# A change to a kernel

A Trainium2 kernel in Tile. Each change is traced through the code before it is run; then its result is given, and at the end why.

## The reference

~~~python
import math
import jax, jax.numpy as jnp
from jax import lax
import numpy as np
D_MODEL = 1024
BATCH = 1
SEQ = 512
DEPTH = 2
HEAD_DIM = 64
N_HEADS_DSWA = 8
DSWA_GROUPS = ((128, 1), (512, 4), (2048, 16))
N_HEADS_DIFF = 4
DIFF_VDIM = 2 * HEAD_DIM
WIDTH_DSWA = N_HEADS_DSWA * HEAD_DIM
WIDTH_DIFF = N_HEADS_DIFF * DIFF_VDIM
MIX_WIDTH = WIDTH_DSWA + WIDTH_DIFF
IN_SPLITS = (WIDTH_DSWA,) * 4 + (WIDTH_DIFF,) * 4
IN_COLS = sum(IN_SPLITS)
ROPE_THETA = 500000.0
ROPE_DIM = HEAD_DIM // 4
PLE_DIM = 256
Q_BLOCK = 128
RMS_EPS = 1e-6
SUBLN_EPS = 1e-5
kernel_name = "hymba_dswa_diffattn_ple"
def rmsnorm(x, g, eps=RMS_EPS):
    xf = x.astype(jnp.float32)
    y = xf * lax.rsqrt(jnp.mean(xf * xf, axis=-1, keepdims=True) + eps)
    return (y * g.astype(jnp.float32)).astype(x.dtype)
def rope_partial(x, pos):
    half = ROPE_DIM // 2
    inv = jnp.power(ROPE_THETA, -jnp.arange(half, dtype=jnp.float32) * (2.0 / ROPE_DIM))
    ang = pos.astype(jnp.float32)[:, None] * inv[None, :]
    cos, sin = jnp.cos(ang), jnp.sin(ang)
    xr = x[..., :ROPE_DIM].astype(jnp.float32)
    x1, x2 = xr[..., :half], xr[..., half:]
    rot = jnp.concatenate([x1 * cos - x2 * sin, x2 * cos + x1 * sin], axis=-1).astype(x.dtype)
    return jnp.concatenate([rot, x[..., ROPE_DIM:]], axis=-1)
def dilated_window_group(q, k, v, window, dilation):
    b, h, s, dh = q.shape
    w = window // dilation
    unit = w * dilation
    sp = -(-s // unit) * unit
    L = sp // dilation
    nb = L // w
    def to_blocks(t):
        t = jnp.pad(t, ((0, 0), (0, 0), (0, sp - s), (0, 0)))
        t = t.reshape(b, h, L, dilation, dh).swapaxes(2, 3)
        return t.reshape(b, h, dilation, nb, w, dh)
    def with_prev(t):
        prev = jnp.pad(t[:, :, :, :-1], ((0, 0), (0, 0), (0, 0), (1, 0), (0, 0), (0, 0)))
        return jnp.concatenate([prev, t], axis=4)
    qb = to_blocks(q)
    kc = with_prev(to_blocks(k))
    vc = with_prev(to_blocks(v))
    sc = jnp.einsum('bhrnqd,bhrnkd->bhrnqk', qb, kc).astype(jnp.float32) * (dh ** -0.5)
    i = jnp.arange(w)[:, None]
    j = jnp.arange(2 * w)[None, :]
    dist = w + i - j
    band = (dist >= 0) & (dist <= w)
    mask = band[None] & ((jnp.arange(nb)[:, None, None] > 0) | (j >= w)[None])
    sc = jnp.where(mask, sc, -jnp.inf)
    m = jnp.max(sc, axis=-1, keepdims=True)
    e = jnp.exp(sc - m)
    den = jnp.sum(e, axis=-1)
    o = jnp.einsum('bhrnqk,bhrnkd->bhrnqd', e, vc.astype(jnp.float32)) / den[..., None]
    lse = m[..., 0] + jnp.log(den)
    def from_blocks(t):
        rest = t.shape[5:]
        t = t.reshape((b, h, dilation, L) + rest).swapaxes(2, 3)
        return t.reshape((b, h, sp) + rest)[:, :, :s]
    return from_blocks(o), from_blocks(lse)
def dilated_attention(q, k, v):
    outs, lses = [], []
    for window, dilation in DSWA_GROUPS:
        o, lse = dilated_window_group(q, k, v, window, dilation)
        outs.append(o)
        lses.append(lse)
    wts = jax.nn.softmax(jnp.stack(lses, axis=0), axis=0)
    return jnp.sum(wts[..., None] * jnp.stack(outs, axis=0), axis=0).astype(q.dtype)
def diff_attention(q, k, v, lam, lambda_init, subln_gain):
    b, h, _, s, dh = q.shape
    nq = s // Q_BLOCK
    qb = q.reshape(b, h, 2, nq, Q_BLOCK, dh).transpose(3, 0, 1, 2, 4, 5)
    kpos = jnp.arange(s)
    def block(args):
        qblk, idx = args
        qpos = idx * Q_BLOCK + jnp.arange(Q_BLOCK)
        sc = jnp.einsum('bhcqd,bhckd->bhcqk', qblk, k).astype(jnp.float32) * (dh ** -0.5)
        causal = kpos[None, :] <= qpos[:, None]
        pr = jax.nn.softmax(jnp.where(causal, sc, -jnp.inf), axis=-1)
        a = pr[:, :, 0] - lam * pr[:, :, 1]
        return jnp.einsum('bhqk,bhkd->bhqd', a.astype(v.dtype), v)
    o = lax.map(block, (qb, jnp.arange(nq)))
    o = o.transpose(1, 2, 0, 3, 4).reshape(b, h, s, DIFF_VDIM)
    return rmsnorm(o, subln_gain, SUBLN_EPS) * (1.0 - lambda_init)
def hybrid_layer(h, p_i, layer_idx, norm_gain, w_in, w_out, lq1, lk1, lq2, lk2,
                 subln_gain, ple_norm_gain, w_ple_gate, w_ple):
    b, s, _ = h.shape
    pos = jnp.arange(s)
    u = rmsnorm(h, norm_gain) @ w_in
    qa, ka, va, ga, qd, kd, vd, gd = jnp.split(u, list(np.cumsum(IN_SPLITS)[:-1]), axis=-1)
    def heads_a(t):
        return t.reshape(b, s, N_HEADS_DSWA, HEAD_DIM).transpose(0, 2, 1, 3)
    qa_h = rope_partial(heads_a(qa), pos)
    ka_h = rope_partial(heads_a(ka), pos)
    oa = dilated_attention(qa_h, ka_h, heads_a(va))
    oa = oa.transpose(0, 2, 1, 3).reshape(b, s, WIDTH_DSWA)
    def heads_b(t):
        return t.reshape(b, s, N_HEADS_DIFF, 2, HEAD_DIM).transpose(0, 2, 3, 1, 4)
    qd_h = rope_partial(heads_b(qd), pos)
    kd_h = rope_partial(heads_b(kd), pos)
    vd_h = vd.reshape(b, s, N_HEADS_DIFF, DIFF_VDIM).transpose(0, 2, 1, 3)
    lambda_init = 0.8 - 0.6 * math.exp(-0.3 * layer_idx)
    lam = (jnp.exp(jnp.sum(lq1.astype(jnp.float32) * lk1.astype(jnp.float32)))
           - jnp.exp(jnp.sum(lq2.astype(jnp.float32) * lk2.astype(jnp.float32)))
           + lambda_init)
    od = diff_attention(qd_h, kd_h, vd_h, lam, lambda_init, subln_gain)
    od = od.transpose(0, 2, 1, 3).reshape(b, s, WIDTH_DIFF)
    y = jnp.concatenate([oa * jax.nn.silu(ga), od * jax.nn.silu(gd)], axis=-1) @ w_out
    h = h + y
    gate = jax.nn.sigmoid(rmsnorm(h, ple_norm_gain) @ w_ple_gate)
    return h + (p_i @ w_ple) * gate
def setup_inputs(seed: int = 0) -> dict:
    key = jax.random.key(seed)
    ks = jax.random.split(key, 16)
    f32 = jnp.float32
    nrm = lambda k, shape, scale: jax.random.normal(k, shape, f32) * scale
    return {
        "x": nrm(ks[0], (BATCH, SEQ, D_MODEL), 1.0),
        "p": nrm(ks[1], (DEPTH, BATCH, SEQ, PLE_DIM), 1.0),
        "attn_norm_gain": 1.0 + nrm(ks[2], (DEPTH, D_MODEL), 0.02),
        "w_in": nrm(ks[3], (DEPTH, D_MODEL, IN_COLS), D_MODEL ** -0.5),
        "w_out": nrm(ks[4], (DEPTH, MIX_WIDTH, D_MODEL), MIX_WIDTH ** -0.5),
        "lambda_q1": nrm(ks[5], (DEPTH, HEAD_DIM), 0.1),
        "lambda_k1": nrm(ks[6], (DEPTH, HEAD_DIM), 0.1),
        "lambda_q2": nrm(ks[7], (DEPTH, HEAD_DIM), 0.1),
        "lambda_k2": nrm(ks[8], (DEPTH, HEAD_DIM), 0.1),
        "subln_gain": 1.0 + nrm(ks[9], (DEPTH, DIFF_VDIM), 0.02),
        "ple_norm_gain": 1.0 + nrm(ks[10], (DEPTH, D_MODEL), 0.02),
        "w_ple_gate": nrm(ks[11], (DEPTH, D_MODEL, D_MODEL), D_MODEL ** -0.5),
        "w_ple": nrm(ks[12], (DEPTH, PLE_DIM, D_MODEL), 0.5 * PLE_DIM ** -0.5),
        "final_norm_gain": 1.0 + nrm(ks[13], (D_MODEL,), 0.02),
    }
def reference(x, p, attn_norm_gain, w_in, w_out, lambda_q1, lambda_k1, lambda_q2,
              lambda_k2, subln_gain, ple_norm_gain, w_ple_gate, w_ple, final_norm_gain):
    h = x
    for i in range(DEPTH):
        h = hybrid_layer(h, p[i], i, attn_norm_gain[i], w_in[i], w_out[i],
                         lambda_q1[i], lambda_k1[i], lambda_q2[i], lambda_k2[i],
                         subln_gain[i], ple_norm_gain[i], w_ple_gate[i], w_ple[i])
    return rmsnorm(h, final_norm_gain)
_drawn_inputs = setup_inputs
def setup_inputs(seed=0):
    import zlib
    import numpy as np
    out = dict(_drawn_inputs(seed))
    spreads = {}
    factors = {'attn_norm_gain': 3.275,
     'subln_gain': 6.817,
     'ple_norm_gain': 8.0,
     'final_norm_gain': 2.745}
    for name, (base, spread) in spreads.items():
        noise = np.random.default_rng([zlib.crc32(name.encode()), seed]).standard_normal(out[name].shape)
        drawn = base * np.exp(spread * noise) if base else spread * noise
        out[name] = __import__('jax').numpy.asarray(drawn.astype(out[name].dtype))
    for name, factor in factors.items():
        out[name] = (out[name] * factor).astype(out[name].dtype)
    return out
~~~

## The kernel

This version passes the check below. Parts that the changes do not touch are left out, as marked.

~~~python
import bisect
import math
import numpy as np
import concourse.bass as bass
from concourse import mybir
from concourse.masks import make_identity
F32 = mybir.dt.float32
F32R = mybir.dt.float32r
AF = mybir.ActivationFunctionType
OP = mybir.AluOpType
PSUM = bass.MemoryType.PSUM
DRAM = bass.MemoryType.DRAM
D = 1024
S = 512
DEPTH = 2
HD = 64
PLE = 256
T = S // 128
KB = D // 128
ROPE_THETA = 500000.0
ROPE_DIM = 16
NEG = -1.0e30
EPS = 1e-6
SUB_EPS = 1e-5
QOFF = [0, 128, 384, 768]
UNITS = 48
def const_tables():
    half = ROPE_DIM // 2
    inv = np.power(np.float32(ROPE_THETA),
                   -np.arange(half, dtype=np.float32) * np.float32(2.0 / ROPE_DIM)).astype(np.float32)
    ang = (np.arange(S, dtype=np.float32)[:, None] * inv[None, :]).astype(np.float32)
    cos, sin = np.cos(ang).T, np.sin(ang).T
    c = np.ones((128, S), np.float32)
    s = np.zeros((128, S), np.float32)
    for h in (0, 64):
        c[h:h + half] = cos
        c[h + half:h + ROPE_DIM] = cos
        s[h:h + half] = -sin
        s[h + half:h + ROPE_DIM] = sin
    r = np.arange(128)[:, None]
    k = np.arange(512)[None, :]
    dist = 384 + r - k
    mult = (((dist >= 0) & (dist <= 128)).astype(np.int64) + ((dist >= 0) & (dist % 4 == 0))
            + ((dist >= 0) & (dist % 16 == 0)))
    ma = np.where(mult > 0, 8.0 * np.log(np.maximum(mult, 1)), NEG).astype(np.float32)
    md = np.where(dist >= 0, 0.0, NEG).astype(np.float32)
    return np.ascontiguousarray(np.stack([c, s, ma, md], axis=1))
class Plan:
    def __init__(self):
        self.pieces, self.items = [], []
    def pe(self, t, us, f, *a):
        self.pieces.append((t, len(self.pieces), us, f, a))
    def at(self, t, us, f, *a):
        self.items.append((t, us, f, a))
    def run(self, machine):
        clock, places, times, todo = 0.0, [], [], []
        for t, n, us, f, a in sorted(self.pieces, key=lambda x: x[:2]):
# ... lines 58 to 61 left out
        for n, (t, us, f, a) in enumerate(self.items):
# ... lines 63 to 67 left out
class Machine:
    def __init__(self, nc):
        self.log, self.call = [], 0
        self.eng = {"PE": nc.tensor, "ACT": nc.scalar, "DVE": nc.vector, "POOL": nc.gpsimd, "SP": nc.sync}
    def proxy(self, e):
        return Proxy(self, e)
    @staticmethod
    def region(ap):
# ... lines 76 to 90 left out
        for st, n in free[:-1]:
# ... lines 92 to 97 left out
        return (p0 // 32, (p0 + np_ + 31) // 32), m
    def add(self, e, op, args, kw):
        outs = [args[0]] + ([kw["accum_out"]] if kw.get("accum_out") is not None else [])
        ins = [a for a in list(args[1:]) + [v for k, v in kw.items() if k != "accum_out"]
               if hasattr(a, "ap") and hasattr(a, "offset")]
        self.log.append((e, op, args, kw, outs, ins, self.call))
# ... lines 104 to 110 left out
        acc = kw.get("accum_out") is not None
# ... lines 112 to 151 left out
    def schedule(self):
# ... lines 153 to 162 left out
        N = len(nodes)
# ... lines 164 to 196 left out
        def lag(i):
            c = done[i]
            return c[0] + 2.0 + c[1] / 200e3 if isinstance(c, tuple) else c
# ... lines 200 to 213 left out
        for _ in range(N):
# ... lines 215 to 221 left out
            t, e = best
            i = min((i for i in waiting[e] if ready_at[i] <= t + 1e-9), key=lambda i: (want[i], i))
            waiting[e].remove(i)
            order.append((t, len(order), i))
# ... lines 226 to 242 left out
    def replay(self):
        for i in self.schedule():
            e, op, args, kw = self.log[i][:4]
            getattr(self.eng[e], op)(*args, **kw)
class Proxy:
    def __init__(self, machine, e):
        self.machine, self.e = machine, e
    def __getattr__(self, op):
        def call(*args, **kw):
            self.machine.add(self.e, op, args, kw)
        return call
START = 8.0
MARGIN = 1.5
SEQ = ["vd", "d0", "d1", "va", "a0", "a1", "gd", "ga", "o0", "o1", "p0", "p1"]
QD = [7.6, 8.6, 9.6, 10.6, 11.6, 12.6, 13.6, 14.6]
QA = [19.6, 20.6, 21.6, 22.6, 23.6, 24.6, 25.6, 26.6]
LT, LP, LO = 1.5, 2.15, 1.3
PASSES = ((0, 0), (0, 1), (1, 0))
TO = [0, 512, 896, 1152]
def trunk(tc, x, p, attn_gain, w_in, w_out, lq1, lk1, lq2, lk2, subln, ple_gain, w_gate, w_ple,
          final_gain, tables, out):
    nc = tc.nc
    x2 = x.rearrange("b s d -> (b s) d")
    out2 = out.rearrange("b s d -> (b s) d")
    M = Machine(nc)
    ACT, DVE, POOL, SPQ, PE = (M.proxy(e) for e in ("ACT", "DVE", "POOL", "SP", "PE"))
    mm = PE.matmul
    with tc.tile_pool(name="sb", bufs=1) as sb, tc.tile_pool(name="ps", bufs=1, space=PSUM) as psp, \
            tc.tile_pool(name="dr", bufs=1, space=DRAM) as drp:
        XY = [sb.tile([128, 16 * 512], F32R, name=f"xy{i}") for i in range(2)]
        NPAIR = 5
        RING = sb.tile([128, NPAIR, 2, 2, 512], F32R, name="ring")
        NSTG = 3
        STG = sb.tile([128, NSTG, 2, 512], F32, name="stg")
        QK = sb.tile([128, 2, 6, 512], F32R, name="qk")
        NT = sb.tile([128, 3, 512], F32R, name="nt")
        FR = sb.tile([128, 12 * 512], F32, name="fr")
        PT = sb.tile([128, 2, 1280], F32R, name="pt")
        OF = sb.tile([128, 8, 512], F32, name="of")
        MISC = sb.tile([128, 3, 512], F32, name="misc")
        CT = sb.tile([128, 4, 512], F32, name="ct")
        IDT = sb.tile([128, 128], F32, name="idt")
        ST = sb.tile([128, 192], F32, name="st")
        hsave = drp.tile([S, D], F32, name="hsave")
        BANK = [psp.tile([128, 512], F32, name=f"b{i}") for i in range(8)]
        C, SN, MA, MD = (CT[:, i, :] for i in range(4))
        NHALF = ST[:, 0:4]
        LAM = [ST[:, 4 + l:5 + l] for l in range(DEPTH)]
        GSUB = [ST[:, 8 + l:9 + l] for l in range(DEPTH)]
        SS = ST[:, 16:32]
        RS = ST[:, 32:36]
        VAR = ST[:, 36:40]
        DST = ST[:, 40:56]
        HST = ST[:, 64:128]
        GROW = MISC[0:1, 1:3, :].rearrange("p a n -> p (a n)")
        FRB = FR.rearrange("p (b n) -> p b n", n=512)
        def H(t, h):
            return FRB[:, 2 * t + h, :]
        def HT(t):
            return FR[:, 1024 * t:1024 * (t + 1)]
        def XN(t, h):
            return FRB[:, 8 + 2 * (t % 2) + h, :]
        PB = [FR[:, 1280 * i:1280 * (i + 1)] for i in range(3)]
        RT = [[FR[:, 3840 + 1024 * i + 512 * j:3840 + 1024 * i + 512 * (j + 1)] for j in range(2)]
              for i in range(2)]
        def UT(reg, lo, kb):
            return XY[reg][:, (8 * lo + kb) * 512:(8 * lo + kb + 1) * 512]
        def UT4(reg, lo, k0, t):
            v = XY[reg][:, (8 * lo + k0) * 512:(8 * lo + k0 + 4) * 512]
            return v.rearrange("p (k n) -> p k n", n=512)[:, :, t * 128:(t + 1) * 128]
        def VD(reg, j):
            return XY[reg][:, j * 1024:(j + 1) * 1024].rearrange("p (h s d) -> p h s d", h=4, s=2)
        def VA(reg, j):
            return XY[reg][:, 4096 + j * 1024:4096 + (j + 1) * 1024].rearrange(
                "p (h s d) -> p h s d", h=8, s=2)
        GN = [OF[:, 2 * i:2 * i + 2, :].rearrange("p a n -> p (a n)") for i in range(2)]
        PTF = OF[:, 4:6, :]
        TH = [OF[:, 6 + i, :] for i in range(2)]
        PLT = [PT[:, i, 0:1024].rearrange("p (k n) -> p k n", k=2) for i in range(2)]
        plan = Plan()
        at, pe = plan.at, plan.pe
        nbank = [0]
        NWARM = 11
        def bank():
            nbank[0] += 1
            return BANK[2 + (nbank[0] - 1) % 6]
        def move(dst, src):
            SPQ.dma_start(dst.bitcast(F32), src.bitcast(F32))
        loads = []
        def add_pair(t, us, src, hi, lo, eng):
            loads.append((t, us, src, hi, lo, eng))
        def stage(n):
            return OF[:, 4:6, :] if n == NSTG else STG[:, (n - (n > NSTG)) % NSTG]
        def emit_loads():
            order = sorted(range(len(loads)), key=lambda i: loads[i][:2])
            for n, i in enumerate(order):
                t, us, src, hi, lo, eng = loads[i]
                st = stage(n)
                def load(st=st, src=src):
                    SPQ.dma_start(st, src)
                def high(st=st, hi=hi):
                    ACT.activation(hi, st, AF.Copy)
                def low(k, st=st, hi=hi, lo=lo, eng=eng):
                    eng[k].tensor_sub(lo[:, k], st[:, k], hi[:, k])
                if n <= NSTG:
                    at(-10, 55.0 + 0.1 * n, load)
                else:
                    prev = loads[order[n - NSTG - (n < 2 * NSTG + 1)]]
                    at(prev[0], prev[1] + 3.5, load)
                at(t, us, high)
                for k in range(2):
                    at(t, us + 1.0 + 0.5 * k, low, k)
        npair = [0]
        def chunk(s0, src, k0=0):
            slots = {}
            for r in range(4):
                slot = npair[0] % NPAIR
                npair[0] += 1
                row = (r + k0 // 2) % 4
                slots[row] = slot
                if s0 == 0:
                    t, us = -10, 64.7 + 1.4 * r
                    eng = [DVE, POOL]
                else:
                    t, us = (s0 - 1.5, 0.0) if r == 0 else (s0 - 1 + 0.25 * r, 0.1)
                    eng = [POOL, POOL] if r < 3 else [DVE, POOL]
                add_pair(t, us, src[row], RING[:, slot, 0], RING[:, slot, 1], eng)
            def w(lo, kb):
                return RING[:, slots[kb // 2], lo, kb % 2, :]
            return w
        nunit = [0]
        def unit(s, w, ureg, kind, idx, done, k0=0, cols=slice(0, 512), length=1.0):
            o = BANK[nunit[0] % 2][:, cols]
            nunit[0] += 1
            def part(i):
                kb = (i + k0) % KB
                for n, (ul, wl) in enumerate(PASSES):
                    if kind == "tok":
                        a, b = UT(ureg, ul, kb)[:, idx * 128:(idx + 1) * 128], w(wl, kb)[:, cols]
                    else:
                        a, b = w(wl, kb)[:, idx * 128:(idx + 1) * 128], UT(ureg, ul, kb)
                    mm(o, a, b, start=(i == 0 and n == 0), stop=(i == KB - 1 and n == 2))
            for i in range(KB):
                pe(s + length * i / 8, 0.648 * length, part, i)
            done(s + 0.99 * length, o)
        def sumsq(t, h, eng=ACT):
            acc = SS[:, 2 * t + h:2 * t + h + 1]
            if eng is ACT:
                ACT.activation(XN(t, h), H(t, h), AF.Square, scale=1.0 / 32, accum_out=acc)
            else:
                DVE.tensor_tensor_reduce(XN(t, h), H(t, h), H(t, h), scale=1.0 / D, scalar=0.0,
                                         op0=OP.mult, op1=OP.add, accum_out=acc)
        def rstd(t):
            DVE.tensor_scalar(VAR[:, t:t + 1], SS[:, 2 * t:2 * t + 1], SS[:, 2 * t + 1:2 * t + 2],
                              EPS, op0=OP.add, op1=OP.add)
            POOL.tensor_tensor(RS[:, t:t + 1], VAR[:, t:t + 1], NHALF[:, 0:1], op=OP.pow)
        def xn(t, h, gain):
            DVE.scalar_tensor_tensor(XN(t, h), H(t, h), RS[:, t:t + 1],
                                     gain[:, 512 * h:512 * (h + 1)], op0=OP.mult, op1=OP.mult)
        def norm_T(t0, us0, tt, t, gain, reg):
            at(t0, us0, rstd, t)
            for h in range(2):
                at(t0, us0 + 1.0 + 0.7 * h, xn, t, h, gain)
                b = {}
                def tr(h=h, b=b):
                    b[0] = bank()
                    for k in range(4):
                        PE.transpose(b[0][:, k * 128:(k + 1) * 128],
                                            XN(t, h)[:, k * 128:(k + 1) * 128], IDT)
                def hi(h=h, b=b):
                    ACT.activation(UT4(reg, 0, 4 * h, t), b[0].rearrange("p (k n) -> p k n", n=128), AF.Copy)
                def lo(h=h, b=b):
                    DVE.tensor_sub(UT4(reg, 1, 4 * h, t), b[0].rearrange("p (k n) -> p k n", n=128),
                                   UT4(reg, 0, 4 * h, t))
                pe(tt + 0.13 * h, 0.436, tr)
                at(tt + 0.13 * h, 0.1, hi)
                at(tt + 0.13 * h, 0.65, lo)
        def load_gain(i, src):
            SPQ.dma_start(GN[i], src.partition_broadcast(128))
        def setup():
            DVE.memset(PT[:, 0, 0:512].bitcast(F32), 0.0)
            DVE.memset(NHALF, -0.5)
            for i in range(2):
                for e in range(2):
                    POOL.memset(QK[64 - 64 * e:128 - 64 * e, i, 4 + e].bitcast(F32), 0.0)
            ACT.activation(ST[:, 132:136], NHALF, AF.Exp)
            make_identity(nc, IDT)
        def load_x(t, h=None):
            cols = slice(0, D) if h is None else slice(512 * h, 512 * h + 512)
            SPQ.dma_start(HT(t)[:, cols], x2[t * 128:(t + 1) * 128, cols])
        def load_first_gain():
            SPQ.dma_start(GROW, attn_gain[0].unsqueeze(0))
        def first_gain():
            POOL.partition_broadcast(GN[0], GROW)
        def warm_up():
            b = bank()
            for i in range(NWARM):
                mm(b, PT[:, 0, 0:128], PT[:, 0, 0:512], start=(i == 0), stop=(i == NWARM - 1))
        def load_tables(i):
            SPQ.dma_start(CT[:, 2 * i:2 * i + 2, :], tables[:, 2 * i:2 * i + 2, :])
        LR = MISC[:, 0, :].rearrange("p (l a d) -> p l a d", l=DEPTH, a=4)
        def load_lambdas():
            for l in range(DEPTH):
                for a, v in enumerate((lq1, lk1, lq2, lk2)):
                    SPQ.dma_start(LR[:, l, a, :], v[l].partition_broadcast(128))
                SPQ.dma_start(GSUB[l], subln[l].rearrange("(p o) -> p o", o=1))
        def lambdas():
            tmp = ST[:, 128:132]
            for l in range(DEPTH):
                for c in range(2):
                    DVE.tensor_tensor_reduce(MISC[:, 1, 0:64], LR[:, l, 2 * c], LR[:, l, 2 * c + 1],
                                             scale=1.0, scalar=0.0, op0=OP.mult, op1=OP.add,
                                             accum_out=tmp[:, 2 * l + c:2 * l + c + 1])
            ACT.activation(tmp, tmp, AF.Exp)
            for l in range(DEPTH):
                li = 0.8 - 0.6 * math.exp(-0.3 * l)
                DVE.scalar_tensor_tensor(LAM[l], tmp[:, 2 * l + 1:2 * l + 2], -li,
                                         tmp[:, 2 * l:2 * l + 1], op0=OP.add, op1=OP.subtract)
                DVE.tensor_scalar(GSUB[l], GSUB[l], 0.5 * (1.0 - li), None, op0=OP.mult)
        def st(us, f, *a):
            at(-10, 60 + us, f, *a)
        st(-9, setup)
        st(-8, load_x, 0, 0)
        st(-7, load_x, 0, 1)
        st(-6, load_first_gain)
        for t in range(1, T):
            st((-4.75, -4, -3)[t - 1], load_x, t)
        at(0, 0.5, load_tables, 0)
        at(0, 0.6, load_tables, 1)
        at(0, 0.7, load_lambdas)
        at(3.5, 0, lambdas)
        st(2.0, first_gain)
        pe(-3, 6.0, warm_up)
        pe(-0.05, 1.2, lambda: None)
        for h in range(2):
            st(2.0 + 0.6 * h, sumsq, 0, h, (ACT, DVE)[h])
        norm_T(-10, 63.2, -0.9, 0, GN[0], 0)
        for t in range(1, T):
            for h in range(2):
                at(t - 1, 0.1 * h, sumsq, t, h, (ACT, DVE)[h])
            norm_T(t - 1, 1.0, t - 0.2, t, GN[0], 0)
        nP = [0]
        nst = [0]
        def softmax_rows(b, pr, e, mask):
            r = {}
            buf = QK[:, pr % 2]
            q, k1, k2 = buf[:, e], buf[:, 2 + e], buf[:, 4 + e]
            def qk(i):
                if i == 0:
                    r["P"] = PB[nP[0] % 3]
                    nP[0] += 1
                    s = HST[:, 16 * (nst[0] % 4):16 * (nst[0] % 4) + 16]
                    nst[0] += 1
                    r["m"], r["d"], r["r"] = (s[:, 4 * j:4 * j + 4] for j in range(3))
                if i in (0, 2, 3):
                    r["b"] = bank()
                o = r["b"][:, 128:384] if i == 1 else r["b"][:, 0:(i + 1) * 128]
                r[i] = o
                n = (i + 1) * 128
                mm(o, q[:, i * 128:(i + 1) * 128], k1[:, 0:n], start=True, stop=False)
                mm(o, q[:, i * 128:(i + 1) * 128], k2[:, 0:n], start=False, stop=True)
            def pq(i):
                return r["P"][:, QOFF[i]:QOFF[i] + (i + 1) * 128]
            def mx(i):
                DVE.tensor_tensor_reduce(pq(i), r[i], mask[:, 512 - (i + 1) * 128:], scale=-0.125,
                                         scalar=3.0e38, op0=OP.add, op1=OP.min,
                                         accum_out=r["m"][:, i:i + 1])
            def ex(i):
                ACT.activation(pq(i), pq(i), AF.Exp, bias=r["m"][:, i:i + 1], scale=-1.0,
                               accum_out=r["d"][:, i:i + 1])
            def rec():
                DVE.reciprocal(r["r"], r["d"])
            r["rec"] = rec
            for i in range(4):
                pe(b + (0.0, 0.01, 0.13, 0.26)[i], (0.11, 0.22, 0.33, 0.43)[i], qk, i)
                at(b + (0.01, 0.01, 0.13, 0.26)[i], 0.1 + 0.05 * i, mx, i)
                at(b + 0.26, (0.3, 0.7, 1.2, 1.8)[i], ex, i)
            r["pq"] = pq
            return r
        def transposed(tb, r):
            bk = {}
            W, O = [512, 384, 384], [0, 512, 896]
            def tr(g):
                bk[g] = bank()
                c = 0
                for j in ((0,), (1,), (2, 3))[g]:
                    for i in range(j, 4):
                        PE.transpose(bk[g][:, c:c + 128], r["pq"](i)[:, j * 128:(j + 1) * 128], IDT)
                        c += 128
            def hi(g):
                ACT.activation(PT[:, 0, O[g]:O[g] + W[g]], bk[g][:, :W[g]], AF.Copy)
            def lo(g):
                DVE.tensor_sub(PT[:, 1, O[g]:O[g] + W[g]], bk[g][:, :W[g]], PT[:, 0, O[g]:O[g] + W[g]])
            for g in range(3):
                pe(tb + 0.13 * g, (0.436, 0.327, 0.327)[g], tr, g)
                at(tb + 0.13 * g, 0.1, hi, g)
                at(tb + 0.13 * g, 0.65, lo, g)
        def head_a(l, B, pr, e, vreg):
            b = B + QA[2 * pr + e]
            r = softmax_rows(b, pr, e, MA)
            def norm(i):
                ACT.activation(r["pq"](i), r["pq"](i), AF.Copy, scale=r["r"][:, i:i + 1])
# ... lines 545 to 549 left out
            def pv(j):
                if j == 0:
                    o[0] = bank()
                v = VA(vreg, j)[:, 2 * pr + e].rearrange("p s d -> p (s d)")
                for lo in range(2):
                    mm(o[0][:, j * 128:], v, PT[:, lo, TO[j]:TO[j] + 512 - j * 128],
                       start=(j == 0 and lo == 0), stop=(j == 3 and lo == 1))
            def ev1():
                ACT.activation(MISC[0:64, e, :], o[0][64:128, :], AF.Copy, scale=0.5)
            def ev2():
                DVE.scalar_tensor_tensor(OF[64 * e:64 * e + 64, pr, :], o[0][0:64, :], 0.5, MISC[0:64, e, :],
                                         op0=OP.mult, op1=OP.add)
# ... lines 562 to 564 left out
            at(b + LP + 0.15, 0.65, ev2)
        def head_d(l, B, pr, vreg):
            r1 = softmax_rows(B + QD[2 * pr], pr, 0, MD)
            b = B + QD[2 * pr + 1]
            r2 = softmax_rows(b, pr, 1, MD)
            def lam():
                r2["rec"]()
                DVE.scalar_tensor_tensor(r2["r"], r1["d"], LAM[l], r2["r"], op0=OP.mult, op1=OP.mult)
                DVE.scalar_tensor_tensor(r1["r"], r1["d"], SUB_EPS, r1["d"], op0=OP.mult, op1=OP.mult)
            def comb(i):
                DVE.scalar_tensor_tensor(r1["pq"](i), r2["pq"](i), r2["r"][:, i:i + 1], r1["pq"](i),
                                         op0=OP.mult, op1=OP.add)
# ... lines 577 to 594 left out
            def half(g, s):
                return o[g].rearrange("p (i s d) -> p i s d", i=2, s=2)[:, :, s, :]
            def ev1(g):
                ACT.activation(tmp[:, 2 * g:2 * g + 2, :], half(g, 1), AF.Copy)
            def ev2(g):
                DVE.tensor_add(ot[:, 2 * g:2 * g + 2, :], half(g, 0), tmp[:, 2 * g:2 * g + 2, :])
            def sq(i):
                ACT.activation(jk, ot[:, i, :], AF.Square, accum_out=DST[:, i:i + 1])
            def rs():
                DVE.scalar_tensor_tensor(DST[:, 4:8], DST[:, 0:4], 1.0 / 128, r1["r"], op0=OP.mult, op1=OP.add)
                POOL.tensor_tensor(DST[:, 8:12], DST[:, 4:8], NHALF, op=OP.pow)
            def sc():
                DVE.tensor_mul(ot, ot, DST[:, 8:12].unsqueeze(2).to_broadcast([128, 4, 128]))
            def tr():
                o[2] = bank()
                for i in range(4):
                    PE.transpose(o[2][:, i * 128:(i + 1) * 128], ot[:, i, :], IDT)
            def ev3():
                ACT.activation(OF[:, 4 + pr, :], o[2], AF.Copy, scale=GSUB[l])
            for i in range(4):
                pe(b + LP + 0.07 * i, 0.218 * (i + 1), pv, i)
            for g in range(2):
                at(b + LP + 0.07 + 0.14 * g, 0.1, ev1, g)
                at(b + LP + 0.07 + 0.14 * g, 0.45, ev2, g)
            e = b + LP + 0.21
            for i in range(4):
                at(e, 0.8 + 0.3 * i, sq, i)
            at(e, 2.1, rs)
            at(e, 3.4, sc)
            pe(e + LO, 0.436, tr)
            at(e + LO, 0.1, ev3)
        SHUF = list(range(8, 16)) + list(range(8)) + list(range(16, 32))
        nrt = [0]
        def qk_done(pr, isk):
            def done(t, o):
                r = {}
                buf = QK[:, pr % 2]
                def rot1():
                    r[0] = RT[nrt[0] % 2]
                    nrt[0] += 1
                    DVE.stream_shuffle(r[0][1], o, SHUF)
                    DVE.tensor_mul(r[0][0], o, C)
                def rot2():
                    POOL.tensor_mul(r[0][1], r[0][1], SN)
                    POOL.tensor_add(r[0][0], r[0][0], r[0][1])
                def hi():
                    ACT.activation(NT[:, 2 * isk], r[0][0], AF.Copy)
                def lo():
                    if not isk:
                        DVE.tensor_sub(NT[:, 1], r[0][0], NT[:, 0])
                        return
                    for e in range(2):
                        a = slice(64 * e, 64 * e + 64)
                        DVE.tensor_sub(buf[a, 4 + e], r[0][0][a], NT[a, 2])
                def place_hi():
                    for e in range(2):
                        src = NT[64 * e:64 * e + 64, 2 * isk]
                        move(buf[64 * e:64 * e + 64, 2 * isk + e], src)
                        if isk:
                            move(buf[64 - 64 * e:128 - 64 * e, 2 + e], src)
                def place_lo():
                    for e in range(2):
                        move(buf[64 - 64 * e:128 - 64 * e, e], NT[64 * e:64 * e + 64, 1])
                at(t, 0.05, rot1)
                at(t, 1.3, rot2)
                at(t, 3.9, hi)
                at(t, 4.4, place_hi)
                at(t, 4.4, lo)
                if not isk:
                    at(t, 5.0, place_lo)
            return done
        def v_done(view, nh):
            def done(t, o):
                src = o.rearrange("p (h d) -> p h d", h=nh)
                def hi():
                    ACT.activation(view[:, :, 0, :], src, AF.Copy)
                def lo():
                    DVE.tensor_sub(view[:, :, 1, :], src, view[:, :, 0, :])
                at(t, 0.05, hi)
                at(t, 0.6, lo)
            return done
        def gate_done(kb, ureg, lo_from):
            def done(t, o):
                sg = MISC[:, 2, :]
                def f():
                    ACT.activation(sg, o, AF.Tanh, scale=0.5)
                    DVE.scalar_tensor_tensor(sg, sg, 1.0, o, op0=OP.add, op1=OP.mult)
                def g():
                    DVE.tensor_mul(OF[:, kb, :], OF[:, kb, :], sg)
                def hi():
                    ACT.activation(UT(ureg, 0, kb), OF[:, kb, :], AF.Copy)
                def lo():
                    DVE.tensor_sub(UT(ureg, 1, kb), OF[:, kb, :], UT(ureg, 0, kb))
                at(t, 0.05, f)
                at(t, 1.3, g)
                at(t, 2.0, hi)
                at(max(t, lo_from + 0.1 * (kb % 4)), 2.5, lo)
            return done
        def wout_done(t, h):
            def done(s, o):
                def add():
                    DVE.tensor_add(H(t, h), H(t, h), o)
                at(s, 0.05, add)
                at(s, 0.7, sumsq, t, h)
            return done
        def ple_done(t, h, r, cols=slice(0, 512)):
            def done(s, o):
                th = TH[t % 2][:, cols]
                hh = H(t, h)[:, cols]
                def f():
                    ACT.activation(th, o, AF.Tanh, scale=0.5)
                    DVE.scalar_tensor_tensor(th, th, 1.0, r[0][:, cols], op0=OP.add, op1=OP.mult)
                def g():
                    DVE.tensor_add(hh, hh, th)
                at(s, 0.05, f)
                at(s, 1.3, g)
                if cols == slice(0, 512):
                    at(s, 1.9, sumsq, t, h)
            return done
        def last_norm(s):
# ... lines 715 to 717 left out
            def half_sumsq(i):
                c = (a, b)[i]
                DVE.tensor_tensor_reduce(TH[t % 2][:, c], H(t, 1)[:, c], H(t, 1)[:, c], scale=1.0 / D,
                                         scalar=0.0, op0=OP.mult, op1=OP.add, accum_out=acc[i])
            def gained():
                POOL.tensor_mul(XN(t, 0), H(t, 0), GN[0][:, 0:512])
                POOL.tensor_mul(XN(t, 1)[:, a], H(t, 1)[:, a], GN[0][:, 512:768])
            def partial():
                DVE.tensor_scalar(VAR[:, t:t + 1], SS[:, 2 * t:2 * t + 1], acc[0], EPS, op0=OP.add, op1=OP.add)
            def scale():
                POOL.tensor_tensor(VAR[:, t:t + 1], VAR[:, t:t + 1], acc[1], op=OP.add)
                POOL.tensor_tensor(RS[:, t:t + 1], VAR[:, t:t + 1], NHALF[:, 0:1], op=OP.pow)
            def finish():
                rows = slice(t * 128, (t + 1) * 128)
                ACT.activation(XN(t, 0), XN(t, 0), AF.Copy, scale=RS[:, t:t + 1])
                SPQ.dma_start(out2[rows, 0:512], XN(t, 0))
                DVE.scalar_tensor_tensor(XN(t, 1)[:, b], H(t, 1)[:, b], RS[:, t:t + 1], GN[0][:, 768:1024],
                                         op0=OP.mult, op1=OP.mult)
                DVE.tensor_scalar(XN(t, 1)[:, a], XN(t, 1)[:, a], RS[:, t:t + 1], None, op0=OP.mult)
                SPQ.dma_start(out2[rows, 512:1024], XN(t, 1))
            at(s + 0.495, 1.8, half_sumsq, 0)
            at(s + 0.495, 1.9, gained)
            at(s + 0.495, 1.95, partial)
            at(s + 0.99, 1.8, half_sumsq, 1)
            at(s + 0.99, 1.9, scale)
            at(s + 0.99, 2.0, finish)
        for l in range(DEPTH):
            B = UNITS * l
            X, Y = l % 2, 1 - l % 2
            wi = w_in[l]
            at_of = {name: B + 4 * i for i, name in enumerate(SEQ)}
            def qk_chunk(name, g):
                s0 = at_of[name]
                w = chunk(s0, wi[CHUNK[name]])
                for n, c in enumerate((0, 2, 1, 3)):
                    unit(s0 + n, w, X, "col", c, qk_done(2 * g + n // 2, n % 2))
            def v_chunk(name, view, nh):
                s0 = at_of[name]
                w = chunk(s0, wi[CHUNK[name]])
                for t in range(T):
                    unit(s0 + t, w, X, "tok", t, v_done(view(Y, t), nh))
            def g_chunk(name, kb0):
                s0 = at_of[name]
                w = chunk(s0, wi[CHUNK[name]])
                for i in range(4):
                    unit(s0 + i, w, X, "col", i, gate_done(kb0 + i, Y, B + QA[7] + LP + 0.2))
            def o_chunk(name, h):
                s0 = at_of[name]
                w = chunk(s0, w_out[l, h], 4)
                for t in range(T):
                    unit(s0 + t, w, Y, "tok", t, wout_done(t, h), 4)
                    if h:
                        norm_T(s0 + t + 0.99, 1.4, s0 + t + 2.2, t, GN[1], X)
            def p_chunk(name, h):
                s0 = at_of[name]
                w = chunk(s0, w_gate[l, h])
                for t in range(T):
                    r = {}
                    def ple_mm(t=t, r=r):
                        r[0] = bank()
                        n = 0
                        for kb in range(2):
                            for ul, wl in PASSES:
                                mm(r[0], PLT[ul][:, kb, t * 128:(t + 1) * 128], QK[:, h, 2 * wl + kb, :],
                                   start=(n == 0), stop=(n == 5))
                                n += 1
                    pe(s0 + t + (0.7 if t + 1 < T else 0.2), 1.296, ple_mm)
                    e = s0 + t + 0.99
                    if h and l + 1 == DEPTH and t + 1 == T:
# ... lines 787 to 793 left out
                        def save(t=t):
                            SPQ.dma_start(hsave[t * 128:(t + 1) * 128, :], HT(t))
# ... lines 796 to 798 left out
                        def fin(t=t):
                            rstd(t)
                            for k in range(2):
                                xn(t, k, GN[0])
                                SPQ.dma_start(out2[t * 128:(t + 1) * 128, 512 * k:512 * k + 512], XN(t, k))
# ... lines 804 to 825 left out
            def reload(t, l=l):
                SPQ.dma_start(HT(t), (x2 if l == 0 else hsave)[t * 128:(t + 1) * 128, :])
            for t in range(T):
                at(B + 29.6 + 0.1 * t, 0, reload, t)
            def load_p(l=l):
                SPQ.dma_start(PTF, p[l])
            def p_hi(kb):
                ACT.activation(PLT[0][:, kb, :], PTF[:, kb, :], AF.Copy, scale=0.5)
            def p_lo(kb):
                DVE.scalar_tensor_tensor(PLT[1][:, kb, :], PTF[:, kb, :], 0.5, PLT[0][:, kb, :],
                                         op0=OP.mult, op1=OP.subtract)
# ... lines 837 to 848 left out
_INS = ["x", "p", "attn_norm_gain", "w_in", "w_out", "lambda_q1", "lambda_k1", "lambda_q2", "lambda_k2",
        "subln_gain", "ple_norm_gain", "w_ple_gate", "w_ple", "final_norm_gain"]
def layout(name, a):
    a = np.asarray(a)
    if name == "p":
        a = a[:, 0].transpose(0, 2, 1).reshape(DEPTH, 2, 128, S).transpose(0, 2, 1, 3)
    elif name in ("w_in", "w_out", "w_ple_gate", "w_ple"):
        if name == "w_in":
            qa, ka, va, ga, qd, kd, vd, gd = np.split(a, 8, axis=2)
            cols = [c[:, :, 256 * g:256 * g + 256] for q, k in ((qa, ka), (qd, kd)) for g in range(2) for c in (q, k)]
            a = np.concatenate(cols + [va, ga, vd, gd], axis=2)
        d, k, n = a.shape
        a = a.reshape(d, k // 256, 2, 128, n // 512, 512).transpose(0, 4, 1, 3, 2, 5)
    return np.ascontiguousarray(a)
CHUNK = {"a0": 0, "a1": 1, "d0": 2, "d1": 3, "va": 4, "ga": 5, "vd": 6, "gd": 7}
def kernel(**inputs):
    import concourse.bacc as _bacc
    import concourse.tile as _tile
    from concourse.bass_utils import run_bass_kernel_spmd as _run
    nc = _bacc.Bacc("TRN2", target_bir_lowering=False, num_devices=1, dynamic_dma_scratch_size=1024)
    arrays, args = {}, []
    for name in _INS + ["tables"]:
        a = const_tables() if name == "tables" else layout(name, inputs[name])
        arrays[f"in_{name}_dram"] = a
        args.append(nc.dram_tensor(f"in_{name}_dram", a.shape, mybir.dt.from_np(a.dtype),
                                   kind="ExternalInput").ap())
    args.append(nc.dram_tensor("out_0_dram", (1, S, D), F32, kind="ExternalOutput").ap())
    with _tile.TileContext(nc) as tc:
        trunk(tc, *args)
# ... lines 878 to 880 left out
~~~

## The check

Each version is built for the chip and then run in the instruction-level simulator with its race detector on. The run must end, and the outputs must be finite and agree with the reference within bounds. A version can fail by a data race, a semaphore race, a deadlock, NaN or inf, wrong values, a read of memory that it has not written, or a refusal by the build. The simulator fills memory that was never written with NaN and refuses most reads of bytes that still belong to an earlier tile. Tile gives a tile its slot at its first write; tiles of one tag take their slots in the order in which the code first writes them, while other ready work may be reordered; a deadlock over slots is found when the kernel is built.

## Change 1, to the kernel above

~~~diff
--- before.py
+++ after.py
@@ -260,7 +260,7 @@
 PASSES = ((0, 0), (0, 1), (1, 0))
 TO = [0, 512, 896, 1152]
 def trunk(tc, x, p, attn_gain, w_in, w_out, lq1, lk1, lq2, lk2, subln, ple_gain, w_gate, w_ple,
-          final_gain, tables, out):
+          final_gain, tables, xt, gt, out):
     nc = tc.nc
     x2 = x.rearrange("b s d -> (b s) d")
     out2 = out.rearrange("b s d -> (b s) d")
@@ -281,6 +281,9 @@
         OF = sb.tile([128, 8, 512], F32, name="of")
         MISC = sb.tile([128, 3, 512], F32, name="misc")
         CT = sb.tile([128, 4, 512], F32, name="ct")
+        CR = sb.tile([128, 3, 512], F32, name="cr")
+        ONES = sb.tile([128, 128], F32, name="ones")
+        GT = sb.tile([128, KB], F32, name="gt")
         IDT = sb.tile([128, 128], F32, name="idt")
         ST = sb.tile([128, 192], F32, name="st")
         hsave = drp.tile([S, D], F32, name="hsave")
@@ -291,10 +294,11 @@
         GSUB = [ST[:, 8 + l:9 + l] for l in range(DEPTH)]
         SS = ST[:, 16:32]
         RS = ST[:, 32:36]
+        RS0 = ST[:, 136:140]
         VAR = ST[:, 36:40]
         DST = ST[:, 40:56]
         HST = ST[:, 64:128]
-        GROW = MISC[0:1, 1:3, :].rearrange("p a n -> p (a n)")
+        C0, SN0, RB = (CR[:, i, :] for i in range(3))
         FRB = FR.rearrange("p (b n) -> p b n", n=512)
         def H(t, h):
             return FRB[:, 2 * t + h, :]
@@ -322,7 +326,7 @@
         plan = Plan()
         at, pe = plan.at, plan.pe
         nbank = [0]
-        NWARM = 11
+        NWARM = 14
         def bank():
             nbank[0] += 1
             return BANK[2 + (nbank[0] - 1) % 6]
@@ -345,7 +349,7 @@
                 def low(k, st=st, hi=hi, lo=lo, eng=eng):
                     eng[k].tensor_sub(lo[:, k], st[:, k], hi[:, k])
                 if n <= NSTG:
-                    at(-10, 55.0 + 0.1 * n, load)
+                    at(-10, 54.05 + 0.1 * n, load)
                 else:
                     prev = loads[order[n - NSTG - (n < 2 * NSTG + 1)]]
                     at(prev[0], prev[1] + 3.5, load)
@@ -361,7 +365,7 @@
                 row = (r + k0 // 2) % 4
                 slots[row] = slot
                 if s0 == 0:
-                    t, us = -10, 64.7 + 1.4 * r
+                    t, us = -10, 62.0 + 0.05 * r
                     eng = [DVE, POOL]
                 else:
                     t, us = (s0 - 1.5, 0.0) if r == 0 else (s0 - 1 + 0.25 * r, 0.1)
@@ -385,6 +389,18 @@
             for i in range(KB):
                 pe(s + length * i / 8, 0.648 * length, part, i)
             done(s + 0.99 * length, o)
+        def units_by_rows(w, ureg, dones):
+            o = [BANK[0], BANK[1], bank(), bank()]
+            def part(r, t):
+                for kb in (2 * r, 2 * r + 1):
+                    for n, (ul, wl) in enumerate(PASSES):
+                        mm(o[t], UT(ureg, ul, kb)[:, t * 128:(t + 1) * 128], w(wl, kb),
+                           start=(kb == 0 and n == 0), stop=(kb == KB - 1 and n == 2))
+            for r in range(4):
+                for t in range(T):
+                    pe(r + 0.25 * t, 1.362, part, r, t)
+            for t in range(T):
+                dones[t](3.2 + 0.25 * t, o[t])
         def sumsq(t, h, eng=ACT):
             acc = SS[:, 2 * t + h:2 * t + h + 1]
             if eng is ACT:
@@ -392,10 +408,10 @@
             else:
                 DVE.tensor_tensor_reduce(XN(t, h), H(t, h), H(t, h), scale=1.0 / D, scalar=0.0,
                                          op0=OP.mult, op1=OP.add, accum_out=acc)
-        def rstd(t):
+        def rstd(t, to=RS):
             DVE.tensor_scalar(VAR[:, t:t + 1], SS[:, 2 * t:2 * t + 1], SS[:, 2 * t + 1:2 * t + 2],
                               EPS, op0=OP.add, op1=OP.add)
-            POOL.tensor_tensor(RS[:, t:t + 1], VAR[:, t:t + 1], NHALF[:, 0:1], op=OP.pow)
+            POOL.tensor_tensor(to[:, t:t + 1], VAR[:, t:t + 1], NHALF[:, 0:1], op=OP.pow)
         def xn(t, h, gain):
             DVE.scalar_tensor_tensor(XN(t, h), H(t, h), RS[:, t:t + 1],
                                      gain[:, 512 * h:512 * (h + 1)], op0=OP.mult, op1=OP.mult)
@@ -426,14 +442,37 @@
                 for e in range(2):
                     POOL.memset(QK[64 - 64 * e:128 - 64 * e, i, 4 + e].bitcast(F32), 0.0)
             ACT.activation(ST[:, 132:136], NHALF, AF.Exp)
+            POOL.memset(ONES, 1.0)
             make_identity(nc, IDT)
-        def load_x(t, h=None):
-            cols = slice(0, D) if h is None else slice(512 * h, 512 * h + 512)
-            SPQ.dma_start(HT(t)[:, cols], x2[t * 128:(t + 1) * 128, cols])
-        def load_first_gain():
-            SPQ.dma_start(GROW, attn_gain[0].unsqueeze(0))
-        def first_gain():
-            POOL.partition_broadcast(GN[0], GROW)
+        def load_gt():
+            SPQ.dma_start(GT, gt)
+        def load_xt(r):
+            SPQ.dma_start(FRB[:, 2 * r:2 * r + 2, :], xt[:, 2 * r:2 * r + 2, :])
+        def xt_hi(kb):
+            ACT.activation(UT(0, 0, kb), FRB[:, kb, :], AF.Copy, scale=GT[:, kb:kb + 1])
+        def xt_lo(kb):
+            DVE.scalar_tensor_tensor(UT(0, 1, kb), FRB[:, kb, :], GT[:, kb:kb + 1], UT(0, 0, kb),
+                                     op0=OP.mult, op1=OP.subtract)
+        def load_x(t):
+            SPQ.dma_start(FR[:, 4096 + 1024 * (t % 2):5120 + 1024 * (t % 2)], x2[t * 128:(t + 1) * 128, :])
+        def x_sumsq(t, h):
+            v = FRB[:, 8 + 2 * (t % 2) + h, :]
+            acc = SS[:, 2 * t + h:2 * t + h + 1]
+            if h:
+                ACT.activation(v, v, AF.Square, scale=1.0 / 32, accum_out=acc)
+            else:
+                DVE.tensor_tensor_reduce(v, v, v, scale=1.0 / D, scalar=0.0, op0=OP.mult, op1=OP.add,
+                                         accum_out=acc)
+        def spread_rstd():
+            b = bank()
+            for t in range(T):
+                diag = MISC[:, 1, t * 128:(t + 1) * 128]
+                POOL.tensor_scalar(diag, IDT, RS0[:, t:t + 1], None, op0=OP.mult)
+            for t in range(T):
+                mm(b[:, t * 128:(t + 1) * 128], ONES, MISC[:, 1, t * 128:(t + 1) * 128], start=True, stop=True)
+            ACT.activation(RB, b, AF.Copy)
+            DVE.tensor_mul(C0, C, b)
+            DVE.tensor_mul(SN0, SN, b)
         def warm_up():
             b = bank()
             for i in range(NWARM):
@@ -462,25 +501,23 @@
         def st(us, f, *a):
             at(-10, 60 + us, f, *a)
         st(-9, setup)
-        st(-8, load_x, 0, 0)
-        st(-7, load_x, 0, 1)
-        st(-6, load_first_gain)
-        for t in range(1, T):
-            st((-4.75, -4, -3)[t - 1], load_x, t)
+        st(-8.5, load_gt)
+        for r in range(4):
+            st(-6 + 0.1 * r, load_xt, r)
         at(0, 0.5, load_tables, 0)
         at(0, 0.6, load_tables, 1)
         at(0, 0.7, load_lambdas)
         at(3.5, 0, lambdas)
-        st(2.0, first_gain)
         pe(-3, 6.0, warm_up)
-        pe(-0.05, 1.2, lambda: None)
-        for h in range(2):
-            st(2.0 + 0.6 * h, sumsq, 0, h, (ACT, DVE)[h])
-        norm_T(-10, 63.2, -0.9, 0, GN[0], 0)
-        for t in range(1, T):
+        for kb in range(KB):
+            st(2.0 + 0.1 * kb, xt_hi, kb)
+            st(2.05 + 0.1 * kb, xt_lo, kb)
+        for t in range(T):
+            st(3.0 + 0.3 * t, load_x, t)
             for h in range(2):
-                at(t - 1, 0.1 * h, sumsq, t, h, (ACT, DVE)[h])
-            norm_T(t - 1, 1.0, t - 0.2, t, GN[0], 0)
+                st(3.1 + 0.3 * t, x_sumsq, t, h)
+            st(3.2 + 0.3 * t, rstd, t, RS0)
+        pe(2.5, 1.9, spread_rstd)
         nP = [0]
         nst = [0]
         def softmax_rows(b, pr, e, mask):
@@ -625,7 +662,8 @@
             at(e + LO, 0.1, ev3)
         SHUF = list(range(8, 16)) + list(range(8)) + list(range(16, 32))
         nrt = [0]
-        def qk_done(pr, isk):
+        def qk_done(pr, isk, l):
+            cos, sin = (C, SN) if l else (C0, SN0)
             def done(t, o):
                 r = {}
                 buf = QK[:, pr % 2]
@@ -633,9 +671,9 @@
                     r[0] = RT[nrt[0] % 2]
                     nrt[0] += 1
                     DVE.stream_shuffle(r[0][1], o, SHUF)
-                    DVE.tensor_mul(r[0][0], o, C)
+                    DVE.tensor_mul(r[0][0], o, cos)
                 def rot2():
-                    POOL.tensor_mul(r[0][1], r[0][1], SN)
+                    POOL.tensor_mul(r[0][1], r[0][1], sin)
                     POOL.tensor_add(r[0][0], r[0][0], r[0][1])
                 def hi():
                     ACT.activation(NT[:, 2 * isk], r[0][0], AF.Copy)
@@ -663,22 +701,30 @@
                 if not isk:
                     at(t, 5.0, place_lo)
             return done
-        def v_done(view, nh):
+        def v_done(view, nh, rs):
             def done(t, o):
                 src = o.rearrange("p (h d) -> p h d", h=nh)
                 def hi():
-                    ACT.activation(view[:, :, 0, :], src, AF.Copy)
+                    ACT.activation(view[:, :, 0, :], src, AF.Copy, **({} if rs is None else {"scale": rs}))
                 def lo():
-                    DVE.tensor_sub(view[:, :, 1, :], src, view[:, :, 0, :])
+                    if rs is None:
+                        DVE.tensor_sub(view[:, :, 1, :], src, view[:, :, 0, :])
+                    else:
+                        DVE.scalar_tensor_tensor(view[:, :, 1, :], src, rs, view[:, :, 0, :],
+                                                 op0=OP.mult, op1=OP.subtract)
                 at(t, 0.05, hi)
                 at(t, 0.6, lo)
             return done
-        def gate_done(kb, ureg, lo_from):
+        def gate_done(kb, ureg, lo_from, l):
             def done(t, o):
                 sg = MISC[:, 2, :]
                 def f():
-                    ACT.activation(sg, o, AF.Tanh, scale=0.5)
-                    DVE.scalar_tensor_tensor(sg, sg, 1.0, o, op0=OP.add, op1=OP.mult)
+                    g = o
+                    if l == 0:
+                        g = RT[kb % 2][0]
+                        DVE.tensor_mul(g, o, RB)
+                    ACT.activation(sg, g, AF.Tanh, scale=0.5)
+                    DVE.scalar_tensor_tensor(sg, sg, 1.0, g, op0=OP.add, op1=OP.mult)
                 def g():
                     DVE.tensor_mul(OF[:, kb, :], OF[:, kb, :], sg)
                 def hi():
@@ -750,17 +796,21 @@
                 s0 = at_of[name]
                 w = chunk(s0, wi[CHUNK[name]])
                 for n, c in enumerate((0, 2, 1, 3)):
-                    unit(s0 + n, w, X, "col", c, qk_done(2 * g + n // 2, n % 2))
+                    unit(s0 + n, w, X, "col", c, qk_done(2 * g + n // 2, n % 2, l))
             def v_chunk(name, view, nh):
                 s0 = at_of[name]
                 w = chunk(s0, wi[CHUNK[name]])
+                dones = [v_done(view(Y, t), nh, None if l else RS0[:, t:t + 1]) for t in range(T)]
+                if s0 == 0:
+                    units_by_rows(w, X, dones)
+                    return
                 for t in range(T):
-                    unit(s0 + t, w, X, "tok", t, v_done(view(Y, t), nh))
+                    unit(s0 + t, w, X, "tok", t, dones[t])
             def g_chunk(name, kb0):
                 s0 = at_of[name]
                 w = chunk(s0, wi[CHUNK[name]])
                 for i in range(4):
-                    unit(s0 + i, w, X, "col", i, gate_done(kb0 + i, Y, B + QA[7] + LP + 0.2))
+                    unit(s0 + i, w, X, "col", i, gate_done(kb0 + i, Y, B + QA[7] + LP + 0.2, l))
             def o_chunk(name, h):
                 s0 = at_of[name]
                 w = chunk(s0, w_out[l, h], 4)
@@ -867,8 +917,13 @@
     from concourse.bass_utils import run_bass_kernel_spmd as _run
     nc = _bacc.Bacc("TRN2", target_bir_lowering=False, num_devices=1, dynamic_dma_scratch_size=1024)
     arrays, args = {}, []
-    for name in _INS + ["tables"]:
-        a = const_tables() if name == "tables" else layout(name, inputs[name])
+    for name in _INS + ["tables", "xt", "gt"]:
+        if name == "xt":
+            a = np.ascontiguousarray(np.asarray(inputs["x"])[0].T.reshape(KB, 128, S).transpose(1, 0, 2))
+        elif name == "gt":
+            a = np.ascontiguousarray(np.asarray(inputs["attn_norm_gain"])[0].reshape(KB, 128).T)
+        else:
+            a = const_tables() if name == "tables" else layout(name, inputs[name])
         arrays[f"in_{name}_dram"] = a
         args.append(nc.dram_tensor(f"in_{name}_dram", a.shape, mybir.dt.from_np(a.dtype),
                                    kind="ExternalInput").ap())
~~~

### Trace

1. Diff, hunk by hunk.
- `trunk` gains `xt`, `gt`; new tiles `CR` [128,3,512], `ONES` [128,128], `GT` [128,8].
- `RS0 = ST[:, 136:140]`; `C0`, `SN0`, `RB` are views of `CR`; `GROW` is removed.
- `NWARM` becomes 14; the first stage loads and the first chunk's splits move earlier.
- `units_by_rows` holds four PSUM banks and runs row by row.
- `rstd` takes a target. The loads are new: `load_gt`, `load_xt` into FR blocks 0-7, `load_x` into FR blocks 8-11.
- `spread_rstd` uses one bank, `MISC[:, 1]`, `ONES`, `CR`. The first layer's norm and transposes are removed.
- `qk_done` picks `C0`/`SN0` for layer 0; `v_done` takes a per-token scale; `gate_done` for layer 0 writes `RT[kb % 2][0]`, part of FR.
- `v_chunk` routes `s0 == 0` to `units_by_rows`; the host side adds `xt` and `gt`.

2. Space. Per partition in bytes, before: XY 65536, RING 40960, STG 12288, QK 24576, NT 6144, FR 24576, PT 10240, OF 16384, MISC 6144, CT 8192, IDT 512, ST 768, in all 216320. The change adds 6144 + 512 + 32 = 6688, giving 223008. Active SBUF is 229376 and `dynamic_dma_scratch_size=1024` leaves about 228,200. It fits, with about 5,200 to spare.

3. ST columns. `RS0` takes 136:140. `tmp` is 128:132, the dummy Exp 132:136, `HST` 64:128. There is no overlap in the printed lines.

4. Layouts. `xt` is `x.T` as (8,128,512) transposed to [128, 8, 512], so element (p, kb, s) is x[s, 128kb+p]. `GT[:, kb]` is the gain of feature 128kb+p. `xt_hi` scales `FRB[:, kb, :]` by it into `UT(0,0,kb)`, and `xt_lo` takes product minus high part. Both write F32R tiles directly. `load_xt` r=0 fills blocks 0-1, r=3 fills 6-7, all before kb=0..7 are read at 62.0 to 62.75.

5. Statistics. `load_x` t=0 fills FR[4096:5120], t=1 fills [5120:6144], t=2 returns to [4096:5120]. `x_sumsq` for t=0 is planned at 63.1 and the t=2 load at 63.6, so the read comes first in the log. Blocks 8-11 are disjoint from the xt blocks 0-7. Each `acc` gets a sum over 512 columns divided by 1024, and `rstd` adds the two with EPS.

6. `spread_rstd`. `diag` is IDT scaled by a per-partition value, on POOL with SBUF operands only. `ONES.T @ diag` puts rs of token n into column n of every partition. Four matmuls with `start=True` write disjoint columns of one bank; does a later start spoil an earlier block? The Trainium skill's PSUM page says the flag clears written-bits, not data, and none of the four accumulates. `tensor_mul(C0, C, b)` has one PSUM input. `CT` is loaded at (0, 0.5), before place 2.5. `MISC[:, 1]` is next used by `lambdas` at 3.5, later in the log.

7. Banks of `units_by_rows`. At planning, `bank()` yields BANK[2] and BANK[3], with BANK[0] and BANK[1] named. At run time `warm_up` takes BANK[4] and `spread_rstd` BANK[5]. Each group starts at r=0 (kb=0, n=0) and stops at r=3 (kb=7, n=2). Interleaved groups are in different banks. Pieces run at 0, 0.25, ..., 3.75; `dones` for t are at 3.2+0.25t, after that t's last piece at 3+0.25t. The next `unit` use of BANK[0] is at 4. This closes as far as printed; `run` is partly left out.

8. Scaling of the layer-0 products. q and k columns are tokens, so multiplying by C·rs and SN·rs equals rotation of normalised values; the shuffle moves partitions only. Values have tokens on partitions and use `RS0[:, t:t+1]`. Gate columns are tokens and use `RB`. The arithmetic is right. `GN[0]` is no longer needed by layer 0's input norm; its later loading is in left-out lines.

9. `gate_done` temporary. Quoted: `g = RT[kb % 2][0]` then `DVE.tensor_mul(g, o, RB)`. By the definition `FR[:, 3840 + 1024 * i + 512 * j:...]`, `RT[0][0]` is FR[3840:4352] and `RT[1][0]` is FR[4864:5376]. What else holds FR while gates run? `gd` is at place 24 and `ga` at 28. During `gd`, PB occupies FR[0:3840], so no overlap, and the last rotation (done at 23.99, hi and lo within 4.4 µs) is logged before the first gate write at 24.99, a unit of about 5.2 µs later.

10. `ga` against the residual reload. `at(B + 29.6 + 0.1 * t, 0, reload, t)` loads `HT(t)` = FR[1024t:1024(t+1)] from `x2` for layer 0. For t=3 this is place 29.9, FR[3072:4096]. `ga` units finish at 28.99, 29.99, 30.99, 31.99, and `f` is 0.05 µs after each. The first chunk index is `kb0`, set in a left-out call; if `kb0` is 0 or 4, i=0 and i=2 have even kb. Then i=2 at 30.99 writes FR[3840:4352], after the reload at 29.9. The overlap is FR[3840:4096], which is columns 768 to 1023 of `HT(3)`. Were `kb0` odd, i=3 at 31.99 would do the same, so parity does not rescue it.

11. Can anything restore those columns? The next writer is `wout_done`, `DVE.tensor_add(H(t, h), H(t, h), o)`. For t=3, h=1, `H` is FRB block 7, FR[3584:4096], and the unit runs at place 36+3. No printed reload lies between. Ordering by dependencies keeps the log's order, gate write after reload, so both the scheduler and Tile preserve the fault faithfully. No race arises; the add simply reads pre-activation gate values where x should be.

12. Size. For 128 tokens (384-511) and 256 columns, x of unit spread is replaced by a normalised projection whose spread is about 3.3, because `attn_norm_gain` is scaled by 3.275, and indexed by feature row rather than token. That enters `h` of layer 0, the norms, `hsave` and layer 1, then the output. Everything stays finite.

13. Other places. The memory behind `g` is written before it is read, operands are legal, and FR[4096:4352] lies in block 8, XN scratch, rewritten before use. No earlier build refusal is visible.

14. Weighing. The one fault found is certain on every schedule that respects program order: the layer-0 `ga` gate temporary overwrites part of the reloaded residual for the last token block. The forecast is a completed run with finite outputs that differ from the reference.

Verdict before the run: it gives wrong values (chance of passing: 5 in 100).

### Result

The version gave wrong values.

~~~text
output 0 (1, 512, 1024): relative error 2.060e-01 (under 2e-2 is asked for); farthest at (0, 421, 127): 4.848383903503418 for -2.0015642642974854
~~~

## Trying a fix

Step 10 found this fault. The message's farthest element, (0, 421, 127), is token 421, inside the 384-511 block whose `HT(3)` residual `g = RT[kb % 2][0]` overwrites; the relative error 2.060e-01 is for the whole output. The temporary needs space above FR[4096], which `RT[kb % 2][1]` supplies.

~~~diff
--- before.py
+++ after.py
@@ -722,5 +722,5 @@
                     g = o
                     if l == 0:
-                        g = RT[kb % 2][0]
+                        g = RT[kb % 2][1]
                         DVE.tensor_mul(g, o, RB)
                     ACT.activation(sg, g, AF.Tanh, scale=0.5)
~~~

The temporaries become FR[4352:4864] and FR[5376:5888], clear of all `HT` rows and of `PB`. Rotations that use them are logged before the gates, and `wout_done` reaches the `XN` blocks only after them. No space or PSUM bank is added. The remaining risk is an unprinted user of FR above 4096 during the gates, or a second value error beneath this one; both look small. Chance of passing: 91 in 100.

The patched version passed the check.

The run confirms that moving layer 0's gate temporary to `RT[kb % 2][1]` removes the wrong values; it does not show which `ga` unit did the damage, and the patched version was not run on a chip. The patch cures the fault: it gives up no part of the change, adds no wait, and still alternates two disjoint slices. Another place to mend is `reload`: it could be moved after `ga`'s last `f` and before the first `wout_done` add to the same rows, at the price of a later load.

## Why change 1 failed

The deciding rule comes from the code: scratch must not overlap a live residual. Before the change `f` read `o` straight from PSUM and wrote only `sg`, in `MISC`, and the rotations of layer 0 had left `RT` before `reload` refilled `HT(3)`. Keeping the accesses ordered would preserve these wrong values, so a chip would give them too; not run.

The trace in hindsight. The forecast was right. Step 10 decided it, by setting `RT[0][0]` against the reload of `HT(3)`, and step 11 showed that only the add follows. Recounted, the 223008 bytes and the gate places 28.99 to 31.99 hold. Step 10 left `kb0` open but showed that either parity fails; odd `kb0` would also strike at 29.99. Steps 7 and 11 lean on the partly left-out `run` and `schedule`. The result settles the suspicion of step 12: finite, wrong values. The patched version's pass supports the closings of steps 4 to 8 in the simulator.

To carry over. When a change borrows an existing scratch view at a new place in the plan, compute its column range and compare it with every view of the same tile live then, reloads included, for each value of the alternating index.
